# A change to a kernel

A Trainium2 kernel in raw Bass. Each change is traced through the code before it is run; then its result is given, and at the end why.

## The inputs

From the reference program:

~~~python
D_MODEL = 1024
BATCH = 1
SEQ = 256
DEPTH = 4
N_MIXERS = 3
HEAD_DIM = 64
N_HEADS = 12
MIX_WIDTH = N_HEADS * HEAD_DIM
N_MEM = 256
N_MEM_HEADS = 4
MEM_WIDTH = N_MEM_HEADS * HEAD_DIM
ROPE_DIM = HEAD_DIM // 4
ROPE_THETA = 500000.0
POS_OFFSET_RANGE = 8192
IDX_HEADS = 8
IDX_DIM = 64
TOPK_MAX = 256
QBLOCK_A = 64
DIL_PAIRS = ((128, 1), (512, 4), (2048, 16))
B_GROUP_HEADS = 4
B_V_DIM = MIX_WIDTH // B_GROUP_HEADS
MOBA_BLOCK = 256
MOBA_TOPK = 3
QBLOCK_C = 16
D_FF = -(-8 * D_MODEL // (3 * 256)) * 256
ALPHA = (2 * DEPTH) ** 0.25
BETA = (8 * DEPTH) ** -0.25
LN_EPS = 1e-5
WIDTH_A = 3 * MIX_WIDTH + IDX_HEADS * IDX_DIM + IDX_HEADS + IDX_DIM + MEM_WIDTH
WIDTH_BC = 3 * MIX_WIDTH + MEM_WIDTH
DEPTH_2 = 2
RW_HEADS = 8
RW_HEAD = 64
RW_DIM = RW_HEADS * RW_HEAD
RW_LORA_W = 64
RW_LORA_A = 64
RW_LORA_G = 128
RW_SPLITS = [RW_DIM, 2 * RW_DIM, 3 * RW_DIM, 3 * RW_DIM + RW_LORA_W,
             3 * RW_DIM + RW_LORA_W + RW_LORA_A]
SG_GROUPS = 4
SG_CHUNK = 128
def setup_inputs(seed=0):
    out = dict(first_inputs(seed))
    for name, value in second_inputs(seed + 1).items():
        if name != "x":
            out[name + "_2"] = value
    return out
def setup_inputs(seed=0):
    import zlib
    import numpy as np
    out = dict(_drawn_inputs(seed))
    spreads = {}
    factors = {'mem_ln_g': 8.0,
     'mem_ln_b': 5.239,
     'idx_kn_g': 6.04,
     'idx_kn_b': 8.0,
     'rw_w2_2': 8.0,
     'rw_a0_2': 2.786,
     'rw_k_k_2': 6.945,
     'rw_k_a_2': 4.851,
     'rw_gn_g_2': 8.0,
     'rw_gn_b_2': 8.0,
     'sg_ln_g_2': 8.0,
     'sg_ln_b_2': 8.0,
     'mla_q_norm_2': 8.0,
     'mla_kv_norm_2': 8.0,
     'moe_b_group_2': 8.0,
     'moe_b_expert_2': 8.0}
    for name, (base, spread) in spreads.items():
        noise = np.random.default_rng([zlib.crc32(name.encode()), seed]).standard_normal(out[name].shape)
        drawn = base * np.exp(spread * noise) if base else spread * noise
        out[name] = jnp.asarray(drawn.astype(out[name].dtype))
    for name, factor in factors.items():
        out[name] = (out[name] * factor).astype(out[name].dtype)
    return out
~~~

## The kernel

This version passes the check below. Parts that the changes do not touch are left out, as marked.

~~~python
import math
from contextlib import ExitStack, contextmanager
import numpy as np
import concourse.bass as bass
from concourse import mybir
ALU = mybir.AluOpType
ACT = mybir.ActivationFunctionType
AX = mybir.AxisListType
F32 = mybir.dt.float32
I32 = mybir.dt.int32
U32 = mybir.dt.uint32
P = 128
D = 1024
SEQ = 256
NT = SEQ // P
# ... lines 16 to 109 left out
class Tally:
# ... lines 111 to 114 left out
    def skip(self, k=1):
        self.n += k
    def next(self, k=1):
        self.n += k
        return self.value()
# ... lines 120 to 141 left out
def build(nc, A, out):
    ctx = ExitStack()
    with ctx:
# ... lines 145 to 157 left out
        arena = ctx.enter_context(nc.sbuf_tensor("arena", [P, ARENA], F32))
# ... lines 159 to 210 left out
        PAIR = GATE + 768
# ... lines 212 to 215 left out
        spreadT = at(PAIR + 2560, NT, P)
        pair_y = at(PAIR + 2816, D)
# ... lines 218 to 273 left out
        lin = psum("lin", 4)
# ... lines 275 to 280 left out
        tr_full, tr_done = sem("tr_full"), sem("tr_done")
# ... lines 282 to 295 left out
        pair_out, combined, y_added = sem("pair_out"), sem("combined"), sem("y_added")
# ... lines 297 to 488 left out
        def _(pe):
# ... lines 490 to 492 left out
            t_tr = Tally(tr_done, ahead=2)
# ... lines 494 to 501 left out
            t_y = Tally(y_added)
            t_taken = Tally(y_taken)
            t_selected, t_out = Tally(selected), Tally(pair_out)
# ... lines 505 to 515 left out
            def hold(loads):
                full[place[0] % RING].skip(16 * loads)
                place[0] += 1
            def mm(o, lhsT, rhs, start=True, stop=True):
                return nc.tensor.matmul(o, lhsT, rhs, start=start, stop=stop)
# ... lines 521 to 607 left out
            def transposes(pieces, free_slots=0):
                b = tr_items[0] % 2
                tr_items[0] += 1
                if t_tr.due():
                    pe.wait_ge(tr_done, t_tr.value())
# ... lines 613 to 629 left out
            def await_transposes():
                pe.wait_ge(tr_done, tr_items[0])
# ... lines 632 to 951 left out
                pe.wait_ge(ya_done, 1)
                transposes([p_ab[:, 0, b * P:(b + 1) * P] for b in range(4)])
                for t in range(NT):
                    transposes([p_ab[:, t, 2304 + b * P:2304 + (b + 1) * P] for b in range(4)])
                await_transposes()
                def last_rows():
                    pe.wait_ge(ya_done, 2)
                    transposes([p_ab[:, 1, b * P:(b + 1) * P] for b in range(4)], 2)
                    await_transposes()
                pe.wait_ge(y_read, NT)
                output_linear(mixT, 0, last_rows)
            def mla():
                linear_by_tile(xT, D, MLA_IN, lambda: x_columns(1, 1))
                hold(3)
                pe.wait_ge(vec_for_pe, t_vec.next())
                for b0 in range(0, 4, 2):
                    transposes([mla_p[:, t, (b0 + b) * P:(b0 + b + 1) * P] for b in range(2) for t in range(NT)], 1 if b0 == 0 else 0)
                await_transposes()
                linear(latentT[:, 0:2, :], 256, MLA_HEADS * 96)
                linear(latentT[:, 2:4, :], 256, MLA_HEADS * P)
                pe.wait_ge(vec_for_pe, t_vec.next())
                q_src = lambda t, b: mla_qn[:, t, 2 * b:2 * b + 2, :].rearrange("p h d -> p (h d)")
                k_src = lambda t, b: mla_kn[t][:, 2 * b:2 * b + 2, :].rearrange("p h d -> p (h d)")
                for src in (q_src, k_src):
                    for b0 in range(0, 8, 2):
                        transposes([src(t, b0 + b) for b in range(2) for t in range(NT)])
                transposes([mla_kpe[:, t, :, :].rearrange("p a b -> p (a b)") for t in range(NT)])
                for b0 in range(0, 8, 2):
                    transposes([mla_qpe[:, t, 2 * (b0 + b):2 * (b0 + b) + 2, :, :].rearrange("p h a b -> p (h a b)")
                                for b in range(2) for t in range(NT)])
                await_transposes()
                pairs = []
                for b in range(MLA_HEADS // 2):
                    both = [slice(64 * e, 64 * e + 64) for e in range(2)]
                    qpe = mlaT[:, 17 + b, :] if b < 4 else mlaT_more[:, b - 4, :]
                    pairs.append(([[(mlaT[r, b, :], mlaT[r, 8 + b, :]), (qpe[r, :], mlaT[r, 16, :])] for r in both],
                                  [[mla_kv[:, k, 2 * b + e, 64:128] for k in range(NT)] for e in range(2)], True))
                first = attend_pairs(pairs)
                output_linear(mixT, stored={b: first + 1 + b for b in range(KD)})
            def memory_attention(free_slots):
                even_lin()
                linear_columns(memT, 2, lambda: x_columns(1, free_slots))
                linear(memT, D, D)
                await_transposes()
                linear_columns(xT, 2)
                pe.wait_ge(proj_done, t_proj.n + 2)
                attend([([[(xa_qT[:, 2 * h + b, :], xa_kT[:, 2 * h + b, :]) for b in range(2)]],
                         [(2 * h + b, 0, P, [xa_v[:, k, 256 * h + P * b:256 * h + P * b + P] for k in range(NT)]) for b in range(2)])
                        for h in range(XA_HEADS)])
                pe.wait_ge(pv_done, t_pv.n + 2)
                output_linear(mixT)
            def moe(layer):
                await_transposes()
                s = slot(5)
                w = ring[:, s, 0:KD * 36].rearrange("p (k n) -> p k n", k=KD)
                for t in range(NT):
                    if t == 1:
                        x_columns(1, 1)
                        await_transposes()
                    o = sco[:, 0, t * 64:t * 64 + 36]
                    for k in range(KD):
                        mm(o, xT[:, k, t * P:(t + 1) * P], w[:, k, :], start=k == 0, stop=False)
                    last = mm(o, ring[:, s, router_const("one")], ring[:, s, 512:548], start=False)
                last.then_inc(pe_for_vec, 1)
                pe.wait_ge(vec_for_pe, t_vec.next())
                earlier, every = ring[:, s, router_const("earlier")], ring[:, s, router_const("all")]
                mm(sco[:, 1, 0:COLUMNS], earlier, chosen[:, 0, :])
                mm(sco[:, 1, 64:64 + COLUMNS], every, chosen[:, 0, :], stop=False)
                mm(sco[:, 1, 64:64 + COLUMNS], earlier, chosen[:, 1, :], start=False)
                mm(sco[:, 1, 128:128 + COLUMNS], every, chosen[:, 0, :], stop=False)
                mm(sco[:, 1, 128:128 + COLUMNS], every, chosen[:, 1, :], start=False).then_inc(slots_used, 1)
                banks = [tr_items[0] % 2, 1 - tr_items[0] % 2]
                t_columns = Tally(tr_done)
                t_columns.skip(tr_items[0])
                expert_rows = [slice(0, PLACES), slice(PLACES, 2 * PLACES)]
                def gather():
                    pe.wait_ge(selected, t_selected.next())
                    for half in range(2):
                        for k in range(4):
                            for t in range(NT):
# ... lines 1032 to 1043 stand in the diff
                for s in range(RING):
                    per[full[s]] = 16
                t_y.skip(NT)
                with rounds(pe, PAIRS, per):
                    pe.wait_ge(tr_done, t_columns.next(2))
                    for gate_or_up in range(2):
                        for half in range(2):
                            both = [ring[:, slot(), :].rearrange("p (k n) -> p k n", k=4) for _ in range(2)]
                            for k in range(4):
                                for r, wk in zip(expert_rows, both):
                                    last = mm(sco[r, gate_or_up, :], rowsT[:, 4 * half + k, r], wk[:, k, :],
# ... lines 1055 to 1061 stand in the diff
                        for f in range(2):
# ... lines 1063 to 1073 stand in the diff
                            for n in range(2):
                                for r, wd in zip(expert_rows, both):
                                    last = mm(lin[r, n, :], pair_hT[:, 2 * half + f, r], wd[:, f, n * 512:(n + 1) * 512],
                                              start=half + f == 0, stop=half + f == 2)
                                    if f + n == 2:
                                        last.then_inc(slots_used, 1)
# ... lines 1080 to 1088 stand in the diff
                pe.wait_ge(overflow_known, layer + 1)
                overflow = pe.value_load(ints[0:1, 16 + layer:17 + layer], min_val=0, max_val=1)
                t_loaded, t_hidden, t_added = Tally(rest_loaded[layer]), Tally(rest_hidden[layer]), Tally(rest_added[layer])
                with pe.If(overflow):
                    pe.wait_ge(y_added, t_y.value())
                    with rounds(pe, EXPERTS, {t_loaded: 96, t_hidden: 4, t_added: 1}):
                        pe.wait_ge(rest_loaded[layer], t_loaded.next(96))
                        for f in range(4):
                            for slots, lo in (((0, 1), 0), ((2, 3), SEQ)):
                                for k in range(KD):
                                    wk = ring[:, slots[k // 4], :].rearrange("p (k n) -> p k n", k=4)
                                    last = mm(sco[:, 0, lo:lo + SEQ], wk[:, k % 4, f * P:(f + 1) * P], xT[:, k, :],
                                              start=k == 0, stop=k == KD - 1)
                            last.then_inc(rest_gate_up[layer], 1)
                            pe.wait_ge(rest_hidden[layer], t_hidden.next())
                        pe.wait_ge(rest_added[layer], t_added.next())
                        for f in range(4):
                            wd = ring[:, 4 + f // 2, :].rearrange("p (k n) -> p k n", k=2)
                            for t in range(NT):
                                for n in range(2):
                                    last = mm(lin[:, 2 * t + n, :], rest_hT[:, f, t * P:(t + 1) * P], wd[:, f % 2, n * 512:(n + 1) * 512],
                                              start=f == 0, stop=f == 3)
                        last.then_inc(rest_output[layer], 1)
            pe.wait_ge(x_loaded, 16 * 2)
            for t in range(NT):
                for b in range(0, KD, 4):
                    transposes([x[:, t, (b + j) * P:(b + j + 1) * P] for j in range(4)])
            for layer in range(FIRST_LAYERS):
                kind = kind_of(layer)
                proj = projA if kind == 0 else projBC
                width = WIDTH_A if kind == 0 else WIDTH_BC
                await_transposes()
                if layer == 0:
                    linear(xT, D, width)
                    hold(2)
                    memory_columns()
                    await_transposes()
                    linear(memT, D, 512)
                else:
                    linear_by_tile(xT, D, width, lambda: x_columns(1, 1))
                pe.wait_ge(proj_done, t_proj.n + 2)
                qm = width - MEM_HEADS * DH
                for t in range(1):
                    transposes([proj[:, t2, qm + b * P:qm + (b + 1) * P] for b in range(2) for t2 in range(NT)])
                    transposes([mkv[:, t2, b * P:(b + 1) * P] for b in range(2) for t2 in range(NT)])
                if kind < 2:
                    hold(2 if kind == 0 else 1)
                pe.wait_ge(rope_done, t_rope.next())
                for b0 in range(0, 12, 2):
                    transposes([proj[:, t, (b0 + b) * P:(b0 + b + 1) * P] for b in range(2) for t in range(NT)],
                               1 if b0 == 0 and kind == 0 else 0)
                if kind == 0:
                    for b0 in range(0, 4, 2):
                        transposes([proj[:, t, 2304 + (b0 + b) * P:2304 + (b0 + b + 1) * P] for b in range(2) for t in range(NT)])
                    transposes([ki2[:, t, :, :].rearrange("p a d -> p (a d)") for t in range(NT)])
                await_transposes()
                if kind == 0:
                    for t in range(NT):
                        for h in range(0, IDX_HEADS, 4):
                            for step in range(2):
                                for o in range(2):
                                    if step == 0:
                                        if t_dots.due():
                                            pe.wait_ge(dots_done, t_dots.value())
                                    r = slice(64 * o, 64 * o + 64)
                                    last = mm(sco[:, o, step * SEQ:(step + 1) * SEQ], qkT[r, 12 + h // 2 + step, t * P:(t + 1) * P], qkT[r, 16, :])
                                    if step == 1:
                                        last.then_inc(dots_full, 1)
                    pe.wait_ge(dots_done, t_dots.n + 2)
                pairs, mem_pairs = first_block_pairs(kind, proj)
                t_taken.skip(NT)
                if kind == 1:
                    attend_pairs(mem_pairs)
                    pe.wait_ge(pair_stored, pairs_done[0])
                    attend(first_block_units(kind, proj))
                    pe.wait_ge(pv_done, t_pv.n + 2)
                    output_linear(mixT, 1)
                else:
                    first = attend_pairs(mem_pairs + pairs)
                    output_linear(mixT, 0, order=(0, 1, 2, 3, 6, 7, 4, 5),
# ... lines 1169 to 1176 left out
                t_taken.skip(NT)
                hold(2)
            for layer in range(SECOND_LAYERS):
# ... lines 1180 to 1184 left out
                t_taken.skip(NT)
# ... lines 1186 to 1193 left out
                t_taken.skip(NT)
# ... lines 1195 to 1200 left out
        def _(act):
# ... lines 1202 to 1221 left out
            def evacuate_transposes(dst, rows=P, scale=1.0):
# ... lines 1223 to 1227 left out
                nc.scalar.activation(dst, trp[0:rows, b, 0:n].rearrange("p (a b) -> p a b", a=shape[1]),
                                     ACT.Copy, scale=scale).then_inc(tr_done, 1)
# ... lines 1230 to 1288 left out
            def ffn():
                for u in range(FFN_UNITS):
# ... lines 1291 to 1298 left out
                    if u < FFN_UNITS - FFN_HELD:
                        used.skip(1)
                used.skip(FFN_HELD)
            def mixer_ab():
# ... lines 1303 to 1353 left out
                used.skip(4 + 4 + 1 + 6 + 2)
# ... lines 1355 to 1374 left out
            def mla():
                even_lin()
                evacuate_linear(D, MLA_IN, mla_p)
                used.skip(1)
# ... lines 1379 to 1404 left out
            def moe(layer):
                used.skip(1)
# ... lines 1407 to 1416 left out
                def gathered():
                    for half in range(2):
                        act.wait_ge(tr_full, t_tr.next())
                        nc.scalar.activation(rowsT[:, 4 * half:4 * half + 4, :].rearrange("p a b -> p (a b)"), trp[:, banks[half], :],
                                             ACT.Copy).then_inc(tr_done, 1)
                gathered()
                with rounds(act, PAIRS, {t_tr: 4, used: RING}):
                    act.wait_ge(slots_used, used.next(4))
                    nc.scalar.activation(pair_silu, sco[:, 0, :], ACT.Silu).then_inc(silu_done, 1)
                    used.skip(4)
                    act.wait_ge(tr_full, t_tr.next())
                    nc.scalar.activation(pair_hT.rearrange("p a b -> p (a b)"), trp[:, banks[0], :], ACT.Copy).then_inc(tr_done, 1)
                    act.wait_ge(tr_full, t_tr.next())
                    nc.scalar.activation(spreadT.rearrange("p a b -> p (a b)"), trp[:, banks[1], 0:NT * P], ACT.Copy).then_inc(tr_done, 1)
                    gathered()
                    act.wait_ge(slots_used, used.next(4))
                    nc.scalar.activation(pair_y, lin[:, 0:2, :].rearrange("p a b -> p (a b)"), ACT.Copy).then_inc(pair_out, 1)
# ... lines 1434 to 1443 left out
            for layer in range(FIRST_LAYERS):
# ... lines 1445 to 1448 left out
                if layer == 0:
                    used.skip(1)
# ... lines 1451 to 1458 left out
                if kind == 0:
                    used.skip(1)
# ... lines 1461 to 1468 left out
                if kind == 1:
                    attend_pairs(mem_pairs)
                    attend(4, 3, lambda h: 3 * (h + 1) // 2, 0)
                    used.skip(1)
                else:
                    attend_pairs(mem_pairs + [True] * (HEADS // 2))
                used.skip(4 + 1)
# ... lines 1476 to 1480 left out
                used.skip(1)
                columns(xT)
            for layer in range(SECOND_LAYERS):
# ... lines 1484 to 1487 left out
                used.skip(4 + 1)
                tile_columns(xT, 0)
                if layer == 0:
                    used.skip(1)
# ... lines 1492 to 1494 left out
                used.skip(4 + 1)
                columns(xT)
                moe(layer)
                used.skip(1)
# ... lines 1499 to 1511 left out
        def _(dve):
# ... lines 1513 to 1523 left out
            t_y = Tally(y_added)
            t_taken = Tally(y_taken)
            t_combined, t_selection = Tally(combined), Tally(selection_used)
# ... lines 1527 to 1532 left out
            def passed(n, loads=1):
# ... lines 1534 to 1536 left out
                used.skip(n)
# ... lines 1538 to 1706 left out
            def mixer_ab():
# ... lines 1708 to 1753 left out
                t_proj.skip(8)
# ... lines 1755 to 1825 left out
                for t in range(NT):
                    eye = ident[:, :].unsqueeze(1).to_broadcast([P, RW_HEADS, P])
                    for h in range(RW_HEADS):
                        dve.wait_ge(gm_full, t_gm.next())
                        V.tensor_tensor(rw_G[:, h, :], sco[:, h % 2, :], ring[:, const, 0:4 * P], ALU.mult).then_inc(gm_done, 1)
                        t_gm_done.skip(1)
# ... lines 1832 to 1916 left out
            def route():
# ... lines 1918 to 1921 left out
                V.memset(spreadT, 0.0)
                V.memset(pair_y, 0.0).then_inc(pair_out, 1)
# ... lines 1924 to 1937 left out
                    V.tensor_scalar(router[:, t, 8:9], top8[:, t, 0:1], -1.0, None, ALU.mult)
                    ins = V.max_index(ints[:, 8 * t:8 * t + 8], top8[:, t, :], group8[:, t, :])
                ins.then_inc(dve_step, 1)
                dve.wait_ge(dve_step, t_step.next())
                for t in tiles:
                    ins = V.tensor_copy(router[:, t, 0:1], ints[:, 8 * t:8 * t + 1])
                ins.then_inc(dve_step, 1)
                dve.wait_ge(dve_step, t_step.next())
                for t in tiles:
                    ins = V.tensor_scalar(group_hot[:, t, :], numbers[:, 0:GROUPS], router[:, t, 0:1], 1.0, ALU.is_equal, ALU.subtract)
                ins.then_inc(dve_step, 1)
                dve.wait_ge(dve_step, t_step.next())
                ins = V.tensor_scalar(group_hot, group_hot, -MASKED, None, ALU.mult)
                ins.then_inc(dve_step, 1)
                dve.wait_ge(dve_step, t_step.next())
                for t in tiles:
                    ins = V.tensor_tensor(picked[:, t, :, :], logits36[:, t, GROUPS:36].rearrange("p (g e) -> p g e", g=GROUPS),
                                          spread(group_hot[:, t, :], PER_GROUP), ALU.add)
                ins.then_inc(dve_step, 1)
                dve.wait_ge(dve_step, t_step.next())
                experts = [picked[:, t, :, :].rearrange("p g e -> p (g e)") for t in tiles]
                for t in tiles:
                    ins = V.max(top8[:, t, :], experts[t])
                ins.then_inc(dve_step, 1)
                dve.wait_ge(dve_step, t_step.next())
                for t in tiles:
                    ins = V.max_index(ints[:, 8 * t:8 * t + 8], top8[:, t, :], experts[t])
                ins.then_inc(dve_step, 1)
                dve.wait_ge(dve_step, t_step.next())
                for t in tiles:
                    ins = V.tensor_copy(router[:, t, 0:2], ints[:, 8 * t:8 * t + 2])
                ins.then_inc(dve_step, 1)
                for t in tiles:
                    ins = V.tensor_tensor(router[:, t, 10:11], top8[:, t, 1:2], top8[:, t, 0:1], ALU.subtract)
                ins.then_inc(vec_for_act, 1)
                dve.wait_ge(dve_step, t_step.next())
                for t in tiles:
                    ins = V.tensor_scalar(chosen[:, t, 0:EXPERTS], numbers, router[:, t, 0:1], None, ALU.is_equal)
                ins.then_inc(dve_step, 1)
                dve.wait_ge(dve_step, t_step.next())
                for t in tiles:
                    ins = V.scalar_tensor_tensor(chosen[:, t, 0:EXPERTS], numbers, router[:, t, 1:2], chosen[:, t, 0:EXPERTS], ALU.is_equal, ALU.add)
                ins.then_inc(vec_for_pe, 1)
                dve.wait_ge(act_for_vec, t_act.next())
                e2, total, norm, first, second = [router[:, :, c:c + 1] for c in (11, 9, 12, 13, 14)]
                for t in tiles:
                    ins = V.scalar_tensor_tensor(norm[:, t, :], e2[:, t, :], 1.0, total[:, t, :], ALU.add, ALU.mult)
                ins.then_inc(dve_step, 1)
                dve.wait_ge(dve_step, t_step.next())
                for t in tiles:
                    ins = V.reciprocal(first[:, t, :], norm[:, t, :])
                ins.then_inc(dve_step, 1)
                dve.wait_ge(dve_step, t_step.next())
                for t in tiles:
                    ins = V.tensor_tensor(second[:, t, :], first[:, t, :], e2[:, t, :], ALU.mult)
                ins.then_inc(dve_step, 1)
                dve.wait_ge(dve_step, t_step.next())
                for t in tiles:
                    V.tensor_scalar(hot[:, t, :], numbers, router[:, t, 0:1], first[:, t, :], ALU.is_equal, ALU.mult)
                    ins = V.tensor_scalar(gates[:, t, 0:EXPERTS], numbers, router[:, t, 1:2], second[:, t, :], ALU.is_equal, ALU.mult)
                ins.then_inc(dve_step, 1)
                dve.wait_ge(dve_step, t_step.next())
                for t in tiles:
                    V.tensor_tensor(gates[:, t, 0:EXPERTS], gates[:, t, 0:EXPERTS], hot[:, t, :], ALU.add)
                dve.wait_ge(slots_used, used.n)
                V.tensor_reduce(most[:, 0:1], sco[:, 1, 128:128 + EXPERTS], AX.X, ALU.max)
                for t in range(NT):
                    ins = V.tensor_copy(place_of[:, t, :], sco[:, 1, 64 * t:64 * t + COLUMNS])
                ins.then_inc(dve_step, 1)
                dve.wait_ge(dve_step, t_step.next())
            def check_overflow(layer):
                V.tensor_scalar(ints[0:1, 16 + layer:17 + layer], most[0:1, 0:1], float(PLACES), None, ALU.is_gt).then_inc(overflow_known, 1)
            def moe(layer):
                route()
                def select(first):
                    for dst, weight in ((gathering, chosen), (gated, gates)):
                        for t in range(NT):
                            for j in range(2):
                                column = bass.ds(first + j, 1)
                                ins = V.tensor_scalar(dst[:, t, PLACES * j:PLACES * j + PLACES], places, place_of[:, t, column],
# ... lines 2018 to 2031 stand in the diff
                    dve.wait_ge(slots_used, used.next(8))
                    V.tensor_tensor(pair_h, pair_silu, sco[:, 1, :], ALU.mult).then_inc(h_done, 1)
                    used.skip(4)
                    add_combined()
                    dve.wait_ge(selection_used, t_selection.next())
                    select(i * 2 + 2)
                used.skip(-EXPERTS * 6)
                passed(EXPERTS * 6)
                add_combined()
                dve.wait_ge(y_added, t_y.next(2))
                overflow = dve.value_load(ints[0:1, 16 + layer:17 + layer], min_val=0, max_val=1)
                t_rest_silu, t_output, t_added = Tally(rest_silu[layer]), Tally(rest_output[layer]), Tally(rest_added[layer])
                with dve.If(overflow):
                    for t in range(NT):
                        ins = V.scalar_tensor_tensor(late_gates[:, t, :], place_of[:, t, 0:EXPERTS], float(PLACES), gates[:, t, 0:EXPERTS], ALU.is_ge, ALU.mult)
                    ins.then_inc(rest_added[layer], 1)
                    with rounds(dve, EXPERTS, {t_rest_silu: 4, t_output: 1, t_added: 1}) as i:
                        for f in range(4):
                            dve.wait_ge(rest_silu[layer], t_rest_silu.next())
                            V.tensor_tensor(rest_hT[:, f, :], silu_g[:, 0, :], sco[:, 0, SEQ:2 * SEQ], ALU.mult).then_inc(rest_hidden[layer], 1)
                        dve.wait_ge(rest_output[layer], t_output.next())
                        dve.wait_ge(rest_added[layer], t_added.next())
                        for t in range(NT):
                            ins = V.scalar_tensor_tensor(moe_sum[:, t, :], lin[:, 2 * t:2 * t + 2, :].rearrange("p a b -> p (a b)"),
                                                         late_gates[:, t, bass.ds(i, 1)], moe_sum[:, t, :], ALU.mult, ALU.add)
                        ins.then_inc(rest_added[layer], 1)
                    dve.wait_ge(rest_added[layer], t_added.next())
                s = own_slot(2)
                for t in range(NT):
                    normalise(moe_sum, t, s, x)
            V.memset(ones[:, :], 1.0).then_inc(dve_step, 1)
            dve.wait_ge(dve_step, t_step.next())
            dve.wait_ge(input_loaded, 16 * 4)
            dve.wait_ge(pool_step, 1)
            passed(2 * len(chunks_of(WIDTH_A)))
            s = own_slot(2)
            for t in range(NT):
                normalise(memrows, t, s)
            V.tensor_copy(pos_f, ints[:, 0:NT].bitcast(I32)).then_inc(dve_step, 1)
            dve.wait_ge(dve_step, t_step.next())
            for t in range(NT):
                V.tensor_scalar(small[:, 96 + 8 * t:104 + 8 * t], inv_freq, pos_f[:, t:t + 1], None, ALU.mult)
                last = V.tensor_scalar(small[:, 112 + 8 * t:120 + 8 * t], inv_freq, pos_f[:, t:t + 1], None, ALU.mult)
            last.then_inc(dve_step, 1)
            dve.wait_ge(dve_step, t_step.next())
            ROUND = 1.5 * 2.0 ** 23
            TURN = (6.28125, 0.0019340515136718750, 1.2556659146180184e-06)
            whole = [rope_tmp[:, 0, 0:16], rope_tmp[:, 0, 16:32]]
            V.tensor_scalar(whole[0], small[:, 96:112], 1 / (2 * math.pi), 0.25, ALU.mult, ALU.add).then_inc(dve_step, 1)
            dve.wait_ge(dve_step, t_step.next())
            V.tensor_scalar(whole[0], whole[0], ROUND, None, ALU.add).then_inc(dve_step, 1)
            dve.wait_ge(dve_step, t_step.next())
            V.tensor_scalar(whole[1], small[:, 112:128], 1 / (2 * math.pi), ROUND, ALU.mult, ALU.add).then_inc(dve_step, 1)
            dve.wait_ge(dve_step, t_step.next())
            V.tensor_scalar(rope_tmp[:, 0, 0:32], rope_tmp[:, 0, 0:32], ROUND, None, ALU.subtract).then_inc(dve_step, 1)
            dve.wait_ge(dve_step, t_step.next())
            for c in TURN:
                V.scalar_tensor_tensor(small[:, 96:128], rope_tmp[:, 0, 0:32], -c, small[:, 96:128], ALU.mult, ALU.add).then_inc(dve_step, 1)
                dve.wait_ge(dve_step, t_step.next())
            V.tensor_scalar(small[:, 96:112], small[:, 96:112], math.pi / 2, None, ALU.add).then_inc(dve_step, 1)
            dve.wait_ge(dve_step, t_step.next())
            V.tensor_scalar(small[:, 96:128], small[:, 96:128], 3.1415925, -3.1415925, ALU.min, ALU.max).then_inc(vec_for_act, 1)
            dve.wait_ge(act_for_vec, t_act.next())
            for layer in range(FIRST_LAYERS):
                kind = kind_of(layer)
                proj = projA if kind == 0 else projBC
                width = WIDTH_A if kind == 0 else WIDTH_BC
                n_chunks = len(chunks_of(width))
                dve.wait_ge(proj_done, t_proj.next(n_chunks + 1))
                passed(2 if layer == 0 else 2 * n_chunks)
                for t in range(NT):
                    last = rotate(proj[:, t, 0:2 * MIX].rearrange("p (h d) -> p h d", d=DH), rope_cos[:, t, :], rope_sin[:, t, :], ROPE_HALF)
                    if kind == 0:
                        last.then_inc(dve_step, 1)
                        dve.wait_ge(dve_step, t_step.next())
                        last = rotate(proj[:, t, 2304:2816].rearrange("p (h d) -> p h d", d=DH), rope_cos[:, t, :], rope_sin[:, t, :], ROPE_HALF)
                    if t < NT - 1 or kind == 0:
                        last.then_inc(dve_step, 1)
                        dve.wait_ge(dve_step, t_step.next())
                if kind == 0:
# ... lines 2112 to 2149 left out
            for layer in range(SECOND_LAYERS):
# ... lines 2151 to 2159 left out
                t_proj.skip(2 + 4)
# ... lines 2161 to 2188 left out
~~~

## The check

Each version is built for the chip and then run in the instruction-level simulator with its race detector on. The run must end, and the outputs must be finite and agree with the reference within bounds. A version can fail by a data race, a semaphore race, a deadlock, NaN or inf, wrong values, a read of memory that it has not written, or a refusal by the build. The simulator fills memory that was never written with NaN and refuses most reads of bytes that still belong to an earlier tile.

## Change 1, to the kernel above

~~~diff
--- before.py
+++ after.py
@@ -1032,12 +1032,10 @@
                                 last = mm(trp[:, banks[half], k * P:(k + 1) * P], moe_x[:, t, half, k, :], gathering[:, t, :],
                                           start=t == 0, stop=t == NT - 1)
                         last.then_inc(tr_full, 1)
-                def combine():
-                    pe.wait_ge(pair_out, t_out.next())
-                    for t in range(NT):
-                        for n in range(2):
-                            last = mm(lin[:, 2 * (1 - t) + n, :], spreadT[:, t, :], pair_y[:, n * 512:(n + 1) * 512])
-                        last.then_inc(combined, 1)
+                def combine(t):
+                    for n in range(2):
+                        last = mm(lin[:, 2 * (1 - t) + n, :], spreadT[:, t, :], pair_y[:, n * 512:(n + 1) * 512])
+                    last.then_inc(combined, 1)
                 pe.wait_ge(x_ordered, layer + 1)
                 gather()
                 per = {t_selected: 1, t_columns: 4, t_h: 1, t_y: 2, t_out: 1}
@@ -1055,7 +1053,8 @@
                                               start=half + k == 0, stop=half == 1 and k == 3)
                                     if k == 3:
                                         last.then_inc(slots_used, 1)
-                    combine()
+                    pe.wait_ge(pair_out, t_out.next())
+                    combine(1)
                     pe.wait_ge(h_done, t_h.next())
                     for half in range(2):
                         every_second = pair_h[:, half * 256:(half + 1) * 256].rearrange("p (f k) -> p k f", k=2)
@@ -1063,11 +1062,12 @@
                             b = 2 * half + f
                             last = nc.tensor.transpose(trp[:, banks[0], b * P:(b + 1) * P], every_second[:, f, :], ident[:, :])
                     last.then_inc(tr_full, 1)
+                    combine(0)
                     for t in range(NT):
                         last = nc.tensor.transpose(trp[:, banks[1], t * P:(t + 1) * P], gated[:, t, :], ident[:, :])
                     last.then_inc(tr_full, 1)
-                    pe.wait_ge(y_added, t_y.next(2))
-                    pe.wait_ge(tr_done, t_columns.next(2))
+                    pe.wait_ge(y_added, t_y.next())
+                    pe.wait_ge(tr_done, t_columns.next())
                     for half in range(2):
                         both = [ring[:, slot(), :].rearrange("p (k n) -> p k n", k=2) for _ in range(2)]
                         for f in range(2):
@@ -1080,9 +1080,13 @@
                                     elif half + f + n == 0 and r == expert_rows[0]:
                                         last.then_inc(selection_used, 1)
                         if half == 0:
+                            pe.wait_ge(tr_done, t_columns.next())
                             gather()
+                    t_y.skip(1)
                 place[0] += (PAIRS - 1) * RING
-                combine()
+                pe.wait_ge(pair_out, t_out.next())
+                combine(1)
+                combine(0)
                 t_y.skip(NT)
                 tr_items[0] += 4 * PAIRS + 2
                 t_tr.skip(4 * PAIRS + 2)
@@ -2018,14 +2022,14 @@
                                                       weight[:, t, column], ALU.is_equal, ALU.mult)
                     ins.then_inc(selected, 1)
                 def add_combined():
-                    for t in range(NT):
+                    for t in (1, 0):
                         dve.wait_ge(combined, t_combined.next())
                         dve.wait_ge(y_added, t_y.next())
                         V.tensor_tensor(moe_sum[:, t, :], moe_sum[:, t, :], lin[:, 2 * (1 - t):2 * (1 - t) + 2, :].rearrange("p a b -> p (a b)"),
                                         ALU.add).then_inc(y_added, 1)
                 select(0)
                 check_overflow(layer)
-                for t in range(NT):
+                for t in (1, 0):
                     V.tensor_scalar(moe_sum[:, t, :], x[:, t, :], ALPHA_2, None, ALU.mult).then_inc(y_added, 1)
                 with rounds(dve, PAIRS, {t_silu: 1, used: RING, t_combined: 2, t_y: 2, t_selection: 1}) as i:
                     dve.wait_ge(silu_done, t_silu.next())
~~~

### Trace

1. The hunks, in order.
 - Hunk 1: PE `combine()` loses its own `pair_out` wait and its loop, and becomes `combine(t)`. It writes `lin` banks 2*(1-t)+n, reads `spreadT` and `pair_y`, and increments `combined` once.
 - Hunk 2: the PE round waits `pair_out` once and issues `combine(1)` before the `h_done` wait.
 - Hunk 3: `combine(0)` moves behind the `pair_h` transposes. The `y_added` wait falls from two to one, and so does the `tr_done` wait.
 - Hunk 4: the second `tr_done` step goes in front of `gather()`, `t_y.skip(1)` is added, and the tail issues `pair_out` wait, `combine(1)`, `combine(0)`.
 - Hunk 5: DVE `add_combined` and the `moe_sum` initialisation run t in (1, 0).

2. Bank map. `combine(1)` writes `lin` banks 0 and 1; `combine(0)` writes banks 2 and 3. The down projection writes `lin[r, n, :]`, banks 0 and 1, and ACT copies `lin[:, 0:2, :]` to `pair_y`. DVE `add_combined` reads banks 0,1 for t=1 and banks 2,3 for t=0.

3. Which add does the single `y_added` wait cover? Let B be the count when this layer's initialisation begins. The initialisation brings B+2, and PE has `t_y.skip(NT)`, so its tally starts at B+2. In round 0 the wait is B+3. The increments are DVE's, in the order t=1 then t=0, so B+3 is reached by the t=1 add, the reader of banks 0,1. In round 5, ten more increments have passed: the value before is B+12, and the wait is B+13, again the t=1 add. The down matmuls then write only banks 0,1 while DVE may still read 2,3. The Trainium skill's PSUM page states that accesses to different banks run clean. This wait covers exactly the banks written.

4. Is the tally still worth two per round? One `next()` plus `skip(1)` makes 2, which matches `t_y: 2` in `per`. The skip stands at the level of `for half`, inside the `with rounds` body. After the last round the tail's `t_y.skip(NT)` accounts for the last two adds, so `pe.wait_ge(y_added, t_y.value())` in the overflow branch still means all of them.

5. What protects banks 2,3, whose second `y_added` count is no longer awaited? In round 1 `combine(0)` writes them while the round 0 reader is the t=0 add. PE in round 0 runs `gather()`, which waits `selected`. DVE issues `select(i * 2 + 2)` after both adds, and `ins.then_inc(selected, 1)` sits on its last instruction. The same page calls the VectorE queue strict FIFO, so that completion comes after the add's. In addition `h_done` of round 1 is a later DVE instruction, and `combine(0)` follows its wait. The gap closes twice inside the loop.

6. The tail has no `h_done` wait. Does `combine(0)` there overtake the last round's t=0 add? The last round also executes `gather()` at `half == 0`, hence its `selected` wait, and that DVE increment is issued after both adds. The tail is covered by this one line alone.

7. `combine(1)` in round i+1 writes banks 0,1 after ACT's copy: ACT increments `pair_out` on the `pair_y` copy, and PE waits on it first. The DVE read of those banks in round i was covered before the down matmuls. In round 0 the `pair_out` increment comes from DVE's `V.memset(pair_y, 0.0)`, behind the `spreadT` memset in the same queue. Both operands are written.

8. `spreadT` reuse. ACT rewrites it after its second `tr_full` wait of the round. PE issues `combine(0)` before the `gated` transposes that carry this increment, and the skill's TensorE page says matmuls finish in program order. Both reads are therefore past. `pair_y` is rewritten after the down matmuls' `slots_used`, later still. The next combine reads the `spreadT` of this round, ordered by the later `pair_out` on ACT.

9. `tr_done` counts per round. Two at the top cover both `rowsT` evacuations, so both `trp` banks are free for the transposes. ACT then evacuates `banks[0]` to `pair_hT` (third count) and `banks[1]` to `spreadT` (fourth). PE waits the third before the half 0 down matmuls, which read `pair_hT`, written whole by that one activation. It waits the fourth before `gather()`, which writes both banks. The fourth implies the third, and the total is 4, matching `t_columns: 4`.

10. Does the `half == 0` condition spoil this? It holds once per round, so the fourth count is taken exactly once. While half 0 runs, ACT reads `trp` at `banks[1]` and writes `spreadT`; the down matmuls touch `lin`, `pair_hT` and `ring`. `rowsT` is rewritten only after `gather()`'s `tr_full`, and its gate/up readers were issued earlier on PE. No overlap appears.

11. `selection_used` sits on the first down matmul, after the `gated` transposes in program order. DVE may then rewrite `gathering` and `gated`. The last `gathering` read was the previous `gather()`, earlier still. Dropping a `tr_done` count here removes nothing that DVE relied on.

12. DVE side. The first `combined` increment is `combine(1)` and the first add is t=1; the second pair is t=0. In `add_combined` DVE waits B+1 for the t=1 initialisation and B+2 for t=0, matching the swapped initialisation order. Round 1 waits B+3 and B+4, the t=1 and t=0 adds of round 0. Each wait still names the writer of its own `moe_sum` tile. After the final adds, `t_y.next(2)` covers both before `normalise` or the overflow branch.

13. Cycles. PE needs `h_done` before `combine(0)`; DVE posts `h_done` before it waits `combined`. PE needs the t=1 add before the down matmuls; that add needs only `combine(1)` and earlier counts. DVE then waits `selection_used`, which PE posts after the t=1 add and the third `tr_done`. ACT's evacuations need only `tr_full`, posted before. PE's `gather()` needs `selected`, after `selection_used`. The tail's `pair_out` comes from ACT's last copy, and DVE's last `add_combined` waits on the tail. No cycle forms.

14. Work after the layer: in the non-overflow path the next use of `lin` needs normalised x, and DVE reaches `normalise` only after both final adds. The exact later waits are in left-out lines, but that DVE order is printed and unchanged by the swap within it.

15. No operand, shape or size changes. The riskiest new access is `combine(0)` into banks 2,3 at the tail, closed by `pe.wait_ge(selected, t_selected.next())` inside the last `gather()`. No fault was met, so the forecast is a pass.

Verdict before the run: it passes the check (chance of passing: 93 in 100).

### Result

The version passed the check. It also gave the right result on a Trainium2 chip.

## Why change 1 passed

A near version failed with a data race:

~~~text
RaceCondition: Single-core race (core 0)
READ(arena) without proper synchronization with prior op WRITE(arena) which is DVE instruction #1025, but this READ is only synchronized with DVE instructions through #1024.
Prior Instruction I-10813 : DVE TensorScalarPtr out=[dt.float32@arena_set+3072:[[25056, 128], [1, 1024]]] in=[dt.float32@x_set+1024:[[2048, 128], [1, 1024]], 1.4142135623730951] op0=AluOpType.mult reverse0=False op1=AluOpType.bypass reverse1=False apply_transpose=False is_tensor_scalar_addr=False is_scalar_tensor_tensor=False is_tensor_tensor_scan=False negate_second_output=False  update:S[y_added]++1
[cut]
~~~

From that version to this one:

~~~diff
--- before.py
+++ after.py
@@ -2030,5 +2030,5 @@
                 select(0)
                 check_overflow(layer)
-                for t in range(NT):
+                for t in (1, 0):
                     V.tensor_scalar(moe_sum[:, t, :], x[:, t, :], ALPHA_2, None, ALU.mult).then_inc(y_added, 1)
                 with rounds(dve, PAIRS, {t_silu: 1, used: RING, t_combined: 2, t_y: 2, t_selection: 1}) as i:
~~~

DVE counts both `moe_sum` initialisations on `y_added`. With B the count before them, `add_combined` now takes t=1 first and waits for B+1, then t=0 and waits for B+2. `for t in (1, 0):` on the initialisation makes B+1 the completion of the t=1 write.

The near version kept `for t in range(NT):` there. B+1 then meant that tile 0 was written, while the first add read tile 1. The message names this prior write: a `TensorScalarPtr` from `x_set+1024`, the second 1024-column tile, multiplied by 1.4142135623730951, that updates `y_added`. The synchronisation reached only #1024, while the write is #1025. The reading instruction is cut, so it is likely the first add in `add_combined`. The rule comes from code and message: a count orders only the increments up to it. The Trainium skill's VectorE page agrees that DRAIN does not make a same-engine read-after-write safe.

The same order carries the reduced PE wait. In the first round PE waits for B+3, the t=1 add, before the down matmuls write `lin` banks 0 and 1. Banks 2 and 3 are written next by `combine(0)`, after `pe.wait_ge(h_done, t_h.next())`, or in the tail after `gather()` has waited on `selected`; DVE issues both increments after the t=0 add.

The trace in hindsight. The forecast was right. Step 12 decided it: the DVE waits B+1 and B+2 match the swapped initialisation, and B+3 and B+4 match the adds of the first round. Step 3 holds on recount: PE starts at B+2 and reaches B+3 in round 0 and B+13 in round 5. Steps 5 and 6 close banks 2 and 3, and step 9 recounts to four `tr_done` per round. Step 14 leaves later waits to left-out lines. The passing run leaves no race there in the simulator, and the chip run gave the right result.

To carry over. When a change reorders per-tile work that shares one counting semaphore, check that every producer, the initialisation before the loop included, increments in the order in which the consumers' counts assume. A reduced wait must still cover the reader of the banks that are written next, unless another wait already covers it.
